# A change to a kernel

A Trainium2 kernel in Tile. Each change is traced through the code before it is run; then its result is given, and at the end why.

## The inputs

From the reference program:

~~~python
D_MODEL = 1024
BATCH = 1
SEQ = 1024
DEPTH = 2
N_MIXERS = 3
CHUNK = 128
NORM_EPS = 1e-6
OUT_SCALE = 0.5
SSD_EXPAND = 2
SSD_DI = SSD_EXPAND * D_MODEL
SSD_HEADDIM = 64
SSD_HEADS = SSD_DI // SSD_HEADDIM
SSD_GROUPS = 8
SSD_STATE = 128
SSD_CONV = 4
SSD_CONV_DIM = SSD_DI + 2 * SSD_GROUPS * SSD_STATE
SSD_IN = SSD_DI + SSD_CONV_DIM + SSD_HEADS
DT_MIN = 0.001
DT_MAX = 0.1
RET_HEADS = 4
RET_DK = D_MODEL // RET_HEADS
RET_DV = 2 * RET_DK
RET_DVTOT = RET_HEADS * RET_DV
RET_THETA = 10000.0
RET_IN = 2 * RET_HEADS * RET_DK + 2 * RET_DVTOT
DSA_HEADS = 16
DSA_HEADDIM = 64
DSA_KV_HEADS = 4
DSA_GQA = DSA_HEADS // DSA_KV_HEADS
DSA_WIDTH = DSA_HEADS * DSA_HEADDIM
IDX_HEADS = 16
IDX_DIM = 64
TOPK_MAX = 256
Q_BLOCK = 128
ROPE_THETA = 500000.0
ROPE_FRACTION = 4
DSA_SPLITS = (DSA_WIDTH, DSA_KV_HEADS * DSA_HEADDIM, DSA_KV_HEADS * DSA_HEADDIM,
              DSA_WIDTH, IDX_HEADS * IDX_DIM, IDX_DIM, IDX_HEADS)
DSA_IN = sum(DSA_SPLITS)
def setup_inputs(seed: int = 0) -> dict:
    key = jax.random.key(seed)
    kx, k0, k1, k2, k3, kf = jax.random.split(key, 6)
    inputs = {
        "x": jax.random.normal(kx, (BATCH, SEQ, D_MODEL), jnp.float32),
        "positions": jnp.broadcast_to(jnp.arange(SEQ, dtype=jnp.int32), (BATCH, SEQ)),
    }
    inputs.update(_ssd_params(k0, "l0_"))
    inputs.update(_ret_params(k1, "l1_"))
    inputs.update(_dsa_params(k2, "l2_"))
    inputs.update(_ssd_params(k3, "l3_"))
    inputs["final_norm"] = _gain(kf, D_MODEL)
    return inputs
def setup_inputs(seed=0):
    import zlib
    import numpy as np
    out = dict(_drawn_inputs(seed))
    spreads = {}
    factors = {'l0_norm': 3.88,
     'l0_conv_b': 3.863,
     'l0_d_skip': 8.0,
     'l0_gnorm': 5.79,
     'l1_norm': 5.175,
     'l1_gnorm': 8.0,
     'final_norm': 2.702}
    for name, (base, spread) in spreads.items():
        noise = np.random.default_rng([zlib.crc32(name.encode()), seed]).standard_normal(out[name].shape)
        drawn = base * np.exp(spread * noise) if base else spread * noise
        out[name] = __import__('jax').numpy.asarray(drawn.astype(out[name].dtype))
    for name, factor in factors.items():
        out[name] = (out[name] * factor).astype(out[name].dtype)
    return out
~~~

## The kernel

This version passes the check below. Parts that the changes do not touch are left out, as marked.

~~~python
import math
from contextlib import ExitStack
from fractions import Fraction
import numpy as np
import concourse.bacc as bacc
import concourse.bass as bass
import concourse.tile as tile
from concourse import mybir
from concourse.bass_utils import run_bass_kernel_spmd
F32 = mybir.dt.float32
F32R = mybir.dt.float32r
I32 = mybir.dt.int32
# ... lines 13 to 16 left out
P = 128
T = 1024
D = 1024
KT = D // P
NC = T // P
HALF = 512
EPS = 1e-6
SSD_G = 8
SSD_H = 32
SSD_HD = 64
RH = 4
DV = 512
MAGIC = 12582912.0
RSQRT_SEED = float(0x5F3759DF)
VO = dict(n0=0, gn0=8, n1=24, gn1=32, fn=48, dsk=56, cw=72, dtb=232, alog=233)
NV = 265
CO = dict(ident=0, ones=128, tri=256, rowq=384, rowk=416, inv=448)
NCONST = 449
# ... lines 35 to 39 left out
    for _ in range(count):
# ... lines 41 to 52 left out
def merge(*seqs):
    gens = [[iter(g), n, 0] for g, n in seqs]
    while gens:
        gens.sort(key=lambda e: (e[2] + 0.5) / e[1])
        e = gens[0]
        try:
            next(e[0])
            e[2] += 1
        except StopIteration:
            gens.pop(0)
def take(gen, n):
    for _ in range(n):
# ... lines 65 to 70 stand in the diff
def split(nc, hi, lo, src):
    nc.scalar.copy(hi, src)
    nc.vector.tensor_tensor(lo, src, hi.bitcast(F32), ALU.subtract)
class WStream:
    def __init__(self, nc, cx, srcs, ahead, name, pools=None):
        self.nc, self.cx, self.srcs, self.ahead, self.name = nc, cx, srcs, ahead, name
        self.pools = pools or [(cx.gp, 2)]
        self.ring = [pl for pl, n in self.pools for _ in range(n)]
        self.ready, self.next = [], 0
    def prep(self):
        i = self.next
# ... lines 82 to 88 stand in the diff
        hi = pool.tile([P, 1024], F32R, tag="whi", bufs=n, name=f"{self.name}h{i}")
        lo = pool.tile([P, 1024], F32R, tag="wlo", bufs=n, name=f"{self.name}l{i}")
        split(nc, hi, lo, raw)
        self.ready.append((hi, lo))
        self.next += 1
    def get(self):
        while len(self.ready) < 1 + self.ahead and self.next < len(self.srcs):
# ... lines 96 to 101 left out
class Layer0:
    def __init__(self, tc, cx):
        self.tc, self.cx, nc = tc, cx, tc.nc
        self.nc = nc
        con = cx.con
        self.es = ExitStack()
        self.ps = self.es.enter_context(tc.tile_pool(name="ps0", bufs=1, space=PSUM))
        self.sb = self.es.enter_context(tc.tile_pool(name="sb0", bufs=1, side="right"))
        self.ident = con[:, CO["ident"] : CO["ident"] + P]
        self.ones = con[:, CO["ones"] : CO["ones"] + P]
        self.tri = con[:, CO["tri"] : CO["tri"] + P]
        idx = {"dt": 48}
        for g in range(SSD_G):
            for j in range(2):
                idx[("z", g, j)] = 2 * g + j
                idx[("x", g, j)] = 16 + 2 * g + j
            idx[("B", g)] = 32 + g
            idx[("C", g)] = 40 + g
        self.steps = [["dt", ("B", 0), ("C", 0), ("x", 0, 0), ("x", 0, 1)]]
        for g in range(SSD_G):
            nxt = [("B", g + 1), ("C", g + 1), ("x", g + 1, 0), ("x", g + 1, 1)] if g + 1 < SSD_G else []
            self.steps.append(nxt + [("z", g, 0), ("z", g, 1)])
# ... lines 124 to 160 stand in the diff
        for k in range(KT):
            ks = slice(k * P, (k + 1) * P)
            mm3(self.nc, pt, w[0][:, ks], w[1][:, ks], self.hh[k][:, sl], self.hl[k][:, sl], k == 0, k == KT - 1)
        return pt
# ... lines 165 to 178 stand in the diff
        pt = cx.mm_tile("dtt")
        for c in range(NC):
            nc.tensor.transpose(
                pt[:, c * SSD_H : (c + 1) * SSD_H], self.dtT[:, c * P : (c + 1) * P], ident[:SSD_H, :SSD_H]
# ... lines 183 to 189 stand in the diff
        nc.scalar.activation(e, e, AF.Exp, scale=-1.0)
        nc.vector.tensor_scalar(u, e, 1.0, None, ALU.add)
        nc.scalar.activation(l, u, AF.Ln)
        nc.vector.tensor_scalar(a, u, -1.0, None, ALU.add)
        nc.vector.tensor_tensor(e, e, a, ALU.subtract)
        nc.vector.reciprocal(u, u)
        nc.vector.tensor_tensor(e, e, u, ALU.mult)
        nc.vector.tensor_tensor(l, l, e, ALU.add)
# ... lines 198 to 207 left out
        pw = cx.mm_tile("ptot")
        nc.tensor.matmul(pw[:, :W], self.ones, a, start=True, stop=True)
        self.acum, self.cdb, self.wde, self.dth = small("acum"), small("cdb"), small("wde"), small("dth")
        nc.vector.tensor_copy(self.acum, pc[:, :W])
        nc.scalar.activation(self.cdb, pw[:, :W], AF.Exp)
        nc.vector.tensor_tensor(e, pw[:, :W], self.acum, ALU.subtract)
        nc.scalar.activation(e, e, AF.Exp)
        nc.vector.tensor_scalar(self.dth, dt, 0.5, None, ALU.mult)
# ... lines 216 to 222 stand in the diff
        acd = cx.dram.tile([NC * SSD_H, P], F32, name="acd")
        for i in range(2):
            nc.sync.dma_start(acd[i * P : (i + 1) * P, :], acT[:, i * P : (i + 1) * P])
        self.acd = (acd.tensor, acd.offset)
        self.dsk2 = self.tile([P, 16], "dsk2", 1, "dsk2")
        nc.vector.tensor_scalar(self.dsk2, vec[:, VO["dsk"] : VO["dsk"] + 16], 0.5, None, ALU.mult)
        self.mask4 = self.tile([P, P], "mask4", 1, "mask4")
        nc.vector.tensor_scalar(self.mask4, self.tri, 0.25, None, ALU.mult)
        yield
    def conv_unit(self, s):
        nc, cx = self.nc, self.cx
# ... lines 234 to 255 stand in the diff
        nc = self.nc
        g, j = s[1:]
        ws = self.ws.get()
        w = self.tile([P, T], "w", 2, f"w{g}_{j}")
        for h in range(2):
# ... lines 261 to 268 stand in the diff
        for s in lst:
            if s == "dt":
                yield from self.dt_unit()
            elif s[0] == "z":
                yield from self.z_unit(s)
            else:
                yield from self.conv_unit(s)
    def load_decay(self, g, q):
        nc, st = self.nc, self.S[g]
# ... lines 278 to 280 left out
        acb = self.tile([P, 4, 4, P], "acb", 2, f"acb{g}_{q}")
# ... lines 282 to 289 left out
        for h in range(4):
            j, hh = divmod(h, 2)
# ... lines 292 to 300 left out
    def front(self, g, c):
        nc, st, ident = self.nc, self.S[g], self.ident
        BT, CT, X = st[("B",)], st[("C",)], [st[("x", 0)], st[("x", 1)]]
# ... lines 304 to 311 left out
        col = c * SSD_H + g * 4
# ... lines 313 to 315 left out
        nc.vector.tensor_tensor(hv(xdt), hv(pa[:, :256]), bc(self.dth), ALU.mult)
        xde = bn = None
        if c < NC - 1:
            xde = self.tile([P, 256], "xde", 2, f"xde{g}_{c}")
            nc.vector.tensor_tensor(hv(xde), hv(pa[:, :256]), bc(self.wde), ALU.mult)
            bn = self.tile([P, P], "bn", 2, f"bn{g}_{c}")
            nc.scalar.copy(bn, pa[:, 2 * P : 3 * P])
        cbm = self.tile([P, P], "cbm", 2, f"cbm{g}_{c}")
# ... lines 324 to 333 stand in the diff
        nc, st = self.nc, self.S[g]
        CT, X, yT = st[("C",)], [st[("x", 0)], st[("x", 1)]], st["yT"]
        xdt, xde, bn, m = fr
        state = st.get("state")
        q, cc = divmod(c, 4)
        cs = slice(c * P, (c + 1) * P)
        col = c * SSD_H + g * 4
        py = self.ps.tile([P, 512], F32, tag="py", bufs=2, name=f"py{g}_{c}")
# ... lines 342 to 356 left out
        if state is not None:
            tof = self.tile([P, 2, P], "tof", 2, f"tof{g}_{c}")
            nc.vector.tensor_tensor(
                tof, py[:, 2 * P :].rearrange("p (j l) -> p j l", j=2), st["eab", q][:, cc], ALU.mult
            )
            for j in range(2):
                nc.gpsimd.tensor_tensor(yT[j][:, cs], yT[j][:, cs], tof[:, j], ALU.add)
# ... lines 364 to 370 stand in the diff
                hv = lambda t: t.rearrange("p (h d) -> p h d", h=4)
                cd = self.cdb[:, col : col + 4].unsqueeze(2).to_broadcast([P, 4, 64])
                nc.gpsimd.tensor_tensor(hv(s2), hv(state), cd, ALU.mult)
                nc.vector.tensor_tensor(s2, s2, pst, ALU.add)
            st["state"] = s2
    def ssd(self, g):
        st = self.S[g]
        st["yT"] = [self.tile([P, T], "yT", 4, f"yT{g}_{j}") for j in range(2)]
# ... lines 379 to 387 left out
    def norm(self, g, lo, hi):
        nc, cx, st = self.nc, self.cx, self.S[g]
        yT, n, sl = st["yT"], hi - lo, slice(lo, hi)
        for j in range(2):
            nc.vector.tensor_tensor(yT[j][:, sl], yT[j][:, sl], st[("z", j)][:, sl], ALU.mult)
        yield
        sq = [self.tile([P, T], "acc", 2, f"nsq{g}_{j}_{lo}") for j in range(2)]
        for j in range(2):
# ... lines 396 to 402 stand in the diff
            nc.tensor.matmul(pn, self.ones, sq[0][:, bs], start=True, stop=True)
            nc.scalar.activation(rs[:, bs], pn, AF.Ln, scale=1.0 / 256, bias=cx.eps4)
        nc.scalar.activation(rs[:, :n], rs[:, :n], AF.Exp, scale=-0.5)
        for j in range(2):
            gcol = VO["gn0"] + 2 * g + j
            nc.vector.scalar_tensor_tensor(
                yT[j][:, sl], yT[j][:, sl], cx.vec[:, gcol : gcol + 1], rs[:, :n], ALU.mult, ALU.mult
            )
            nc.sync.dma_start(cx.ysp[2 * g + j][:, sl], yT[j][:, sl])
# ... lines 412 to 423 stand in the diff
        for g in range(SSD_G - 1):
            lst = self.steps[g + 1]
            gens = [(self.ssd(g), 9), (self.units(lst), 2 * len(lst))]
            if g:
                gens.append((self.norm(g - 1, 0, T), 4))
            merge(*gens)
# ... lines 430 to 438 stand in the diff
        self.tc, self.cx, self.nc = tc, cx, tc.nc
        self.ws = WStream(
            tc.nc, cx, [wsrc[d][i] for _ in range(2) for d in range(KT) for i in range(2)], 1, name
# ... lines 442 to 460 stand in the diff
        nc, cx = self.nc, self.cx
        for h in range(2):
            for d in range(KT):
                pt = cx.mm_tile(f"{self.name}p{h}_{d}")
                for i in range(2):
                    w = self.ws.get()
                    for kk in range(8):
                        k = 8 * i + kk
                        if kk % 2 == 0:
                            for a in range(k // 2, min(k // 2 + 2, 8)):
                                if h or a < 7 or k == 14:
                                    self.load(h, a)
                        hi, lo = self.ys[h, k // 2]
# ... lines 474 to 492 stand in the diff
        self.cos = sb.tile([P, T], F32, name="cosT")
        self.sin = sb.tile([P, T], F32, name="sinT")
    def half(self, h):
        nc, cx = self.nc, self.cx
        sl = slice(h * HALF, (h + 1) * HALF)
        t = lambda n: self.tmp.tile([P, HALF], F32, tag=n, bufs=1, name=f"{n}{h}")
        ang, na, nb, r = t("ra"), t("rn"), t("rm"), t("rr")
        nc.sync.dma_start(r.bitcast(I32), cx.pos[:, sl].to_broadcast([P, HALF]))
        nc.vector.tensor_copy(ang, r.bitcast(I32))
        nc.vector.tensor_scalar(ang, ang, cx.con[:, CO["inv"] : CO["inv"] + 1], None, ALU.mult)
        c = [float(x) for x in two_pi_parts(6, 10)]
        big = 2048.0
        nc.vector.tensor_scalar(na, ang, 1.0 / (2 * math.pi * big), MAGIC, ALU.mult, ALU.add)
        nc.vector.tensor_scalar(na, na, MAGIC, big, ALU.subtract, ALU.mult)
        step = lambda n, v, src: nc.vector.scalar_tensor_tensor(r, n, -v, src, ALU.mult, ALU.add)
        src = ang
        for i in range(6):
            step(na, c[i], src)
            src = r
        yield
        nc.vector.tensor_scalar(nb, r, 1.0 / (2 * math.pi), MAGIC, ALU.mult, ALU.add)
        nc.vector.tensor_scalar(nb, nb, MAGIC, None, ALU.subtract)
        order = [(na, 0), (na, 1), (na, 2), (nb, 0), (na, 3), (na, 4), (nb, 2), (na, 5), (na, 6), (nb, 4), (na, 7),
                 (na, 8), (na, 9), (nb, 6)]
        src = ang
        for n, i in order:
            step(n, c[i] if n is na else c[i] + c[i + 1], src)
            src = r
            if i == 2:
                yield
        lim = 3.1415925
        nc.vector.tensor_scalar(r, r, lim, -lim, ALU.min, ALU.max)
        nc.scalar.activation(self.sin[:, sl], r, AF.Sin)
        nc.scalar.activation(r, r, AF.Abs)
# ... lines 527 to 581 stand in the diff
        self.sb = self.es.enter_context(tc.tile_pool(name="sbL", bufs=1, reuse_waits="tile"))
        self.gB = self.es.enter_context(tc.tile_pool(name="gB", bufs=1, reuse_waits="tile"))
        seq = []
        for h in range(RH):
            seq += [cx.w1qk[4 * h + i] for i in range(4)]
            seq += [cx.w1g[4 * h + i] for i in range(4)]
            seq += [cx.w1v[4 * h + i] for i in range(4)]
        self.ws = WStream(self.nc, cx, seq, 1, "w1", [(cx.gp, 2), (self.gB, 3)])
    def tile(self, shape, tag, bufs, name, dt=F32):
        return self.sb.tile(shape, dt, tag=tag, bufs=bufs, name=name)
    def qk_unit(self, hd, which, dst):
        nc = self.nc
        w = [self.ws.get(), self.ws.get()]
        for h in range(2):
            sl = slice(h * HALF, (h + 1) * HALF)
            pp = []
            for j in range(2):
                pt = self.cx.mm_tile(f"{which}{hd}_{h}_{j}")
                for k in range(KT):
                    ks = slice(k * P, (k + 1) * P)
                    ht = self.h[h, k]
                    mm3(nc, pt, w[j][0][:, ks], w[j][1][:, ks], ht[:, 0, :], ht[:, 1, :], k == 0, k == KT - 1)
                pp.append(pt)
                if j == 0:
                    yield
# ... lines 607 to 613 stand in the diff
            dst.append(o)
            yield
    def block(self, ws, t, name):
        pt = self.cx.mm_tile(name)
        h, i = divmod(t, 4)
        ts = slice(i * P, (i + 1) * P)
        for k in range(KT):
            ht = self.h[h, k]
            w = ws[k // 2]
            ns = slice((k % 2) * HALF, (k % 2 + 1) * HALF)
            mm3(self.nc, pt, ht[:, 0, ts], ht[:, 1, ts], w[0][:, ns], w[1][:, ns], k == 0, k == KT - 1)
# ... lines 625 to 631 stand in the diff
        yield from self.qk_unit(hd, "k", K)
        ws = [self.ws.get() for _ in range(4)]
        for t in range(NC):
            for pt in self.block(ws, t, f"g{hd}_{t}"):
                if pt is not None:
                    sg = self.tile([P, DV], "sg", 9, f"sg{hd}_{t}")
                    nc.scalar.activation(sg, pt, AF.Silu, scale=self.rnat[:, t : t + 1])
                    G.append(sg)
                yield
        ws = [self.ws.get() for _ in range(4)]
        def v_block(t):
            for pt in self.block(ws, t, f"v{hd}_{t}"):
                if pt is not None:
                    vh = self.tile([P, DV], "vh", 2, f"vh{hd}_{t}", F32R)
                    vl = self.tile([P, DV], "vl", 2, f"vl{hd}_{t}", F32R)
                    r = self.rnat[:, t : t + 1]
                    nc.scalar.activation(vh, pt, AF.Copy, scale=r)
                    nc.vector.scalar_tensor_tensor(vl, pt, r, vh.bitcast(F32), ALU.mult, ALU.subtract)
                    V[t] = (vh, vl)
                yield
        yield from v_block(0)
        fr = self.front(hd, 0, Q, K)
        st = {}
        for c in range(NC):
            nxt = v_block(c + 1) if c + 1 < NC else iter(())
            if next(nxt, 0) is None:
                yield
            nf = self.front(hd, c + 1, Q, K) if c + 1 < NC else None
# ... lines 660 to 665 stand in the diff
        h, i = divmod(c, 4)
        cs = slice(i * P, (i + 1) * P)
        kt, qt = K[h], Q[h]
        rowk = cx.con[:, CO["rowk"] + hd * NC + c : CO["rowk"] + hd * NC + c + 1]
        pk = self.ps.tile([P, 512], F32, tag="pk", bufs=1, name=f"pk{hd}_{c}")
        kn = None
        if c < NC - 1:
# ... lines 673 to 685 left out
        sl = self.tile([P, P], "sl", 2, f"sl{hd}_{c}", F32R)
# ... lines 687 to 694 left out
    def back(self, hd, c, fr, V, G, st):
        nc, cx = self.nc, self.cx
# ... lines 697 to 701 left out
        if c:
            sh, sl = st["S"]
            for j in range(2):
                mm3(nc, po, qs[0][:, j, :], qs[1][:, j, :], sh[:, j, :], sl[:, j, :], False, j == 1)
        if c < NC - 1:
            pS = self.ps.tile([P, 2, DV], F32, tag="S", bufs=1, name=f"pS{hd}_{c}")
# ... lines 708 to 713 left out
            sl = self.tile([P, 2, DV], "Sl", 1, f"Sl{hd}_{c}", F32R)
# ... lines 715 to 725 left out
        nc.scalar.activation(o2, po, AF.Square, scale=rowq, accum_out=ss)
# ... lines 727 to 730 left out
        for _ in range(3):
            nc.vector.scalar_tensor_tensor(t, y, hv, y, ALU.mult, ALU.mult)
            nc.vector.scalar_tensor_tensor(y, t, 1.5, y, ALU.add, ALU.mult)
        nc.vector.tensor_tensor(y, y, rowq, ALU.mult)
        nc.vector.scalar_tensor_tensor(o2, po, y, G[c], ALU.mult, ALU.mult)
        pr = self.ps.tile([P, 4, P], F32, tag="pr", bufs=1, name=f"pr{hd}_{c}")
        for i in range(4):
            nc.tensor.transpose(pr[:, i, :], o2[:, i * P : (i + 1) * P], self.ident)
        oT = self.tile([P, 4, P], "oT", 2, f"oT{hd}_{c}")
        gn = cx.vec[:, VO["gn1"] + 4 * hd : VO["gn1"] + 4 * hd + 4]
# ... lines 741 to 773 stand in the diff
    cx.xT, cx.w0, cx.pos = aps["xT"], aps["w0"], aps["pos"]
    cx.w1qk, cx.w1g, cx.w1v = aps["w1qk"], aps["w1g"], aps["w1v"]
    with ExitStack() as es:
        cpool = es.enter_context(tc.tile_pool(name="cpool", bufs=1))
        cx.gp = es.enter_context(tc.tile_pool(name="gp", bufs=1))
# ... lines 779 to 829 stand in the diff
    out = {}
    out["xT"] = np.ascontiguousarray(g["x"][0].T).reshape(KT, P, T)
    out["pos"] = np.ascontiguousarray(g["positions"])
    w = g["l0_w_in"].reshape(KT, P, -1)
    wp = np.zeros((49, P, KT, P), f)
    wp[:48] = w[:, :, :6144].reshape(KT, P, 48, P).transpose(2, 1, 0, 3)
    wp[48, :, :, :SSD_H] = w[:, :, 6144:].transpose(1, 0, 2)
# ... lines 837 to 862 left out
    con = np.zeros((P, NCONST), f)
# ... lines 864 to 875 left out
def kernel(**inputs):
    arrays = pack(inputs)
    nc = bacc.Bacc("TRN2", target_bir_lowering=False, num_devices=1)
    aps = {
        k: nc.dram_tensor(k, a.shape, mybir.dt.from_np(a.dtype), kind="ExternalInput").ap()
        for k, a in arrays.items()
    }
    aps["outT"] = nc.dram_tensor("outT", (KT, P, T), F32, kind="ExternalOutput").ap()
# ... lines 884 to 888 left out
    outT = r.results[0]["outT"].reshape(D, T)
    return np.ascontiguousarray(outT.T)[None]
~~~

## The check

Each version is built for the chip and then run in the instruction-level simulator with its race detector on. The run must end, and the outputs must be finite and agree with the reference within bounds. A version can fail by a data race, a semaphore race, a deadlock, NaN or inf, wrong values, a read of memory that it has not written, or a refusal by the build. The simulator fills memory that was never written with NaN and refuses most reads of bytes that still belong to an earlier tile. Tile gives a tile its slot at its first write; tiles of one tag take their slots in the order in which the code first writes them, while other ready work may be reordered; a deadlock over slots is found when the kernel is built. The race detector takes semaphore waits and drains, with what follows from them, as order. Queue order serves between TensorE's matmuls and transposes, except in the row-tile case below; on another engine it does not order a compute instruction's write after an earlier compute instruction's read, whatever the distance. It also counts as data races, when nothing orders them, two engines on one PSUM bank and 32-partition quadrant, reads included; two matmuls from different row tiles of one tiling mode into one bank and quadrant; and two Pool instructions in which different Q7 cores both read or both write the same 16 partitions, the cores being counted from each operand's start partition. A wait on an engine's compute instruction covers its earlier compute instructions. Most reads of SBUF or PSUM bytes last written under another tensor's name are refused, padding included.

## Change 1, to the kernel above

~~~diff
--- before.py
+++ after.py
@@ -65,6 +65,9 @@
         if next(gen, StopIteration) is StopIteration:
             return
         yield
+def chain(*gens):
+    for g in gens:
+        yield from g
 def drain(gen):
     for _ in gen:
         pass
@@ -82,7 +85,7 @@
         if i >= len(self.srcs):
             return
         nc = self.nc
-        raw = self.cx.gp.tile([P, 1024], F32, tag="raw", bufs=3, name=f"{self.name}r{i}")
+        raw = self.cx.gp.tile([P, 1024], F32, tag="raw", bufs=self.cx.rawb, name=f"{self.name}r{i}")
         nc.sync.dma_start(raw, self.srcs[i])
         pool = self.ring[i % len(self.ring)]
         n = self.ring.count(pool)
@@ -124,37 +127,46 @@
         seq = [s for st in self.steps for s in st]
         self.ws = WStream(nc, cx, [cx.w0[idx[s]] for s in seq], 1, "w0")
         self.S = [dict() for _ in range(SSD_G)]
+        self.rstd = self.tile([P, T], "rstd", 1, "rstd0")
     def tile(self, shape, tag, bufs, name):
         return self.sb.tile(shape, F32, tag=tag, bufs=bufs, name=name)
+    def xtile(self, name):
+        return self.cx.xs.tile([P, T + 3], F32, tag="xs", bufs=8, name=name)
     def load_x(self):
         nc, cx = self.nc, self.cx
-        self.xr = [self.tile([P, T + 3], "xs", 8, f"xr{k}") for k in range(KT)]
-        for h in range(2):
-            sl = slice(h * HALF, (h + 1) * HALF)
-            for k in range(KT):
-                (nc.sync if k % 2 else nc.scalar).dma_start(self.xr[k][:, sl], cx.xT[k][:, sl])
+        self.xr = [self.tile([P, T], "yT", 4, f"xr{k}") for k in range(4)]
+        for i in range(2):
+            t = self.tile([P, 2, T], "acb", 2, f"xr{4 + 2 * i}")
+            self.xr += [t[:, 0, :], t[:, 1, :]]
         self.hh = [cx.act.tile([P, T], F32R, tag="act", bufs=16, name=f"hh{k}") for k in range(KT)]
         self.hl = [cx.act.tile([P, T], F32R, tag="act", bufs=16, name=f"hl{k}") for k in range(KT)]
-    def normalise(self, h):
+    def split_x(self, h):
         nc, cx = self.nc, self.cx
         sl = slice(h * HALF, (h + 1) * HALF)
-        acc = None
         for k in range(KT):
-            sq = self.tile([P, HALF], "acc", 2, f"sq{h}_{k}")
-            nc.scalar.activation(sq, self.xr[k][:, sl], AF.Square)
-            if acc is not None:
-                nc.vector.tensor_tensor(sq, sq, acc, ALU.add)
-            acc = sq
-        pst = cx.mm_tile(f"st{h}")
-        nc.tensor.matmul(pst, self.ones, acc, start=True, stop=True)
-        rstd = self.tile([P, HALF], "th", 1, f"rstd{h}")
-        nc.scalar.activation(rstd, pst, AF.Ln, scale=1.0 / D, bias=cx.eps)
-        nc.scalar.activation(rstd, rstd, AF.Exp, scale=-0.5)
+            (nc.sync if k % 2 else nc.scalar).dma_start(self.xr[k][:, sl], cx.xT[k][:, sl])
         for k in range(KT):
             xs = self.xr[k][:, sl]
             gain = cx.vec[:, VO["n0"] + k : VO["n0"] + k + 1]
-            nc.vector.scalar_tensor_tensor(xs, xs, gain, rstd, ALU.mult, ALU.mult)
-            split(nc, self.hh[k][:, sl], self.hl[k][:, sl], xs)
+            nc.scalar.activation(self.hh[k][:, sl], xs, AF.Copy, scale=gain)
+            nc.vector.scalar_tensor_tensor(
+                self.hl[k][:, sl], xs, gain, self.hh[k][:, sl].bitcast(F32), ALU.mult, ALU.subtract
+            )
+    def stats(self, h):
+        nc, cx = self.nc, self.cx
+        sl = slice(h * HALF, (h + 1) * HALF)
+        for k in range(KT):
+            nc.scalar.activation(self.xr[k][:, sl], self.xr[k][:, sl], AF.Square)
+        n = KT
+        while n > 1:
+            n //= 2
+            for k in range(n):
+                eng = nc.vector if k % 2 == 0 else nc.gpsimd
+                eng.tensor_tensor(self.xr[k][:, sl], self.xr[k][:, sl], self.xr[k + n][:, sl], ALU.add)
+        pst = cx.mm_tile(f"st{h}")
+        nc.tensor.matmul(pst, self.ones, self.xr[0][:, sl], start=True, stop=True)
+        nc.scalar.activation(self.rstd[:, sl], pst, AF.Ln, scale=1.0 / D, bias=cx.eps)
+        nc.scalar.activation(self.rstd[:, sl], self.rstd[:, sl], AF.Exp, scale=-0.5)
     def project(self, w, h, name):
         pt = self.cx.mm_tile(name)
         sl = slice(h * HALF, (h + 1) * HALF)
@@ -165,14 +177,15 @@
     def dt_unit(self):
         nc, cx, vec = self.nc, self.cx, self.cx.vec
         w = self.ws.get()
-        self.dtT = self.tile([P, T], "yT", 4, "dtT")[:SSD_H]
+        self.dtT = self.tile([P, T], "w", 2, "dtT")[:SSD_H]
         for h in range(2):
             pt = self.project(w, h, f"dt{h}")
+            yield
+            sl = slice(h * HALF, (h + 1) * HALF)
+            nc.vector.tensor_tensor(self.dtT[:, sl], pt[:SSD_H], self.rstd[:SSD_H, sl], ALU.mult)
             nc.scalar.activation(
-                self.dtT[:, h * HALF : (h + 1) * HALF], pt[:SSD_H], AF.Identity,
-                bias=vec[:SSD_H, VO["dtb"] : VO["dtb"] + 1],
+                self.dtT[:, sl], self.dtT[:, sl], AF.Identity, bias=vec[:SSD_H, VO["dtb"] : VO["dtb"] + 1]
             )
-            yield
     def decay(self):
         nc, cx, vec, ident = self.nc, self.cx, self.cx.vec, self.ident
         W = NC * SSD_H
@@ -183,7 +196,7 @@
             )
         small = lambda nm: self.tile([P, W], nm, 1, nm)
         temp = lambda tag, nm: self.tile([P, W], tag, 2, nm)
-        dt = small("dt")
+        dt = temp("tof", "dt")
         e, u, l, a = temp("xdt", "t_e"), temp("xdt", "t_u"), temp("xde", "t_l"), temp("xde", "t_a")
         nc.scalar.activation(e, pt[:, :W], AF.Abs)
         nc.vector.tensor_scalar(dt, pt[:, :W], 0.0, None, ALU.max)
@@ -216,7 +229,7 @@
         nc.vector.scalar_tensor_tensor(self.wde, dt, 0.125, e, ALU.mult, ALU.mult)
         yield
         ptt = cx.mm_tile("pacT")
-        acT = self.tile([P, 2 * P], "acT", 1, "acT")
+        acT = self.tile([P, 2 * P], "tof", 2, "acT")
         for i in range(2):
             nc.tensor.transpose(ptt[:, i * P : (i + 1) * P], self.acum[:, i * P : (i + 1) * P], ident)
         nc.vector.tensor_copy(acT, ptt[:, : 2 * P])
@@ -234,22 +247,22 @@
         g = s[1]
         ci = 2 * g + s[2] if s[0] == "x" else (16 + g if s[0] == "B" else 24 + g)
         w = self.ws.get()
-        pre = self.tile([P, T + 3], "xs", 8, f"pre{ci}")
+        pre = self.xtile(f"pre{ci}")
         nc.gpsimd.memset(pre[:, :3], 0.0)
         for h in range(2):
             pt = self.project(w, h, f"ip{ci}_{h}")
-            nc.scalar.copy(pre[:, 3 + h * HALF : 3 + (h + 1) * HALF], pt)
+            sl = slice(h * HALF, (h + 1) * HALF)
             if h == 0:
                 yield
+            nc.vector.tensor_tensor(pre[:, 3 + h * HALF : 3 + (h + 1) * HALF], pt, self.rstd[:, sl], ALU.mult)
         cw = lambda j: cx.vec[:, VO["cw"] + ci * 5 + j : VO["cw"] + ci * 5 + j + 1]
         acc = self.tile([P, T], "acc", 2, f"acc{ci}")
         nc.scalar.activation(acc, pre[:, 3 : 3 + T], AF.Identity, scale=cw(3), bias=cw(4))
         for j in range(3):
             nc.vector.scalar_tensor_tensor(acc, pre[:, j : j + T], cw(j), acc, ALU.mult, ALU.add)
-        th = self.tile([P, T], "th", 1, f"th{ci}")
-        nc.scalar.activation(th, acc, AF.Tanh, scale=0.5)
         o = pre[:, 3 : 3 + T]
-        nc.vector.scalar_tensor_tensor(o, th, 1.0, acc, ALU.add, ALU.mult)
+        nc.scalar.activation(o, acc, AF.Tanh, scale=0.5)
+        nc.vector.scalar_tensor_tensor(o, o, 1.0, acc, ALU.add, ALU.mult)
         self.S[g][(s[0],) + tuple(s[2:])] = o
         yield
     def z_unit(self, s):
@@ -261,8 +274,9 @@
             pt = self.project(ws, h, f"z{g}_{j}_{h}")
             sl = slice(h * HALF, (h + 1) * HALF)
             th = self.tile([P, HALF], "th", 1, f"tz{g}{j}{h}")
-            nc.scalar.activation(th, pt, AF.Tanh, scale=0.5)
-            nc.vector.scalar_tensor_tensor(w[:, sl], th, 1.0, pt, ALU.add, ALU.mult)
+            nc.vector.tensor_tensor(w[:, sl], pt, self.rstd[:, sl], ALU.mult)
+            nc.scalar.activation(th, w[:, sl], AF.Tanh, scale=0.5)
+            nc.vector.scalar_tensor_tensor(w[:, sl], th, 1.0, w[:, sl], ALU.add, ALU.mult)
             yield
         self.S[g][("z", j)] = w
     def units(self, lst):
@@ -324,10 +338,10 @@
         nc.vector.tensor_tensor(cbm, pa[:, 3 * P :], self.mask4, ALU.mult)
         m = st["acb", q][:, cc]
         for h in range(4):
-            nc.vector.tensor_scalar(
-                m[:, h, :], m[:, h, :], self.acum[:, col + h : col + h + 1], 0.0, ALU.subtract, ALU.min
+            nc.scalar.activation(
+                m[:, h, :], m[:, h, :], AF.Relu, scale=-1.0, bias=self.acum[:, col + h : col + h + 1]
             )
-        nc.scalar.activation(m, m, AF.Exp)
+        nc.scalar.activation(m, m, AF.Exp, scale=-1.0)
         nc.vector.tensor_tensor(m, m, cbm[:, None, :].to_broadcast([P, 4, P]), ALU.mult)
         return xdt, xde, bn, m
     def back(self, g, c, fr):
@@ -364,7 +378,7 @@
         if c < NC - 1:
             pst = self.ps.tile([P, 256], F32, tag="pst", bufs=1, name=f"pst{g}_{c}")
             nc.tensor.matmul(pst, bn, xde, start=True, stop=True)
-            s2 = self.tile([P, 256], "S", 3, f"S{g}_{c}")
+            s2 = self.tile([P, 256], "S", 2, f"S{g}_{c}")
             if state is None:
                 nc.vector.tensor_copy(s2, pst)
             else:
@@ -396,7 +410,7 @@
             nc.scalar.activation(sq[j][:, :n], yT[j][:, sl], AF.Square)
         nc.gpsimd.tensor_tensor(sq[0][:, :n], sq[0][:, :n], sq[1][:, :n], ALU.add)
         yield
-        rs = self.tile([P, T], "th", 1, f"nrs{g}_{lo}")
+        rs = sq[1]
         for b in range(n // HALF):
             bs = slice(b * HALF, (b + 1) * HALF)
             pn = cx.mm_tile(f"pn{g}_{lo}_{b}")
@@ -412,12 +426,15 @@
         yield
     def run(self, tail):
         self.load_x()
-        first = self.units(["dt"])
-        second = self.units([("B", 0)])
-        self.normalise(0)
+        first, second = self.units(["dt"]), self.units([("B", 0)])
+        self.split_x(0)
+        self.nc.scalar.dma_start(self.cx.con, self.cx.con_src)
         next(first)
         next(second)
-        self.normalise(1)
+        self.stats(0)
+        self.split_x(1)
+        next(first)
+        self.stats(1)
         drain(first)
         drain(second)
         merge((self.decay(), 3), (self.units(self.steps[0][2:]), 6))
@@ -430,9 +447,9 @@
         g = SSD_G - 1
         s = self.ssd(g)
         merge((take(s, 5), 5), (self.units(self.steps[g + 1]), 4), (self.norm(g - 1, 0, T), 4))
-        drain(self.norm(g, 0, HALF))
-        merge((s, 4), (tail, 4))
-        drain(self.norm(g, HALF, T))
+        merge((take(s, 2), 2), (self.norm(g, 0, HALF), 3), (take(tail, 1), 1))
+        merge((s, 2), (take(tail, 3), 3))
+        merge((self.norm(g, HALF, T), 3), (tail, 4))
         self.es.close()
 class OutProj:
     def __init__(self, tc, cx, wsrc, ysrc, name, slots, early, evac):
@@ -442,19 +459,16 @@
         )
         self.ysrc, self.name, self.slots, self.early, self.evac = ysrc, name, slots, early, evac
         self.ys = {}
-        self.pending = []
-        self.open = False
-    def load(self, h, i, pool=None, tag=None, bufs=None):
+    def load(self, h, i, slots=None):
         nc, cx = self.nc, self.cx
         if (h, i) in self.ys:
             return
-        if pool is None:
-            pool, tag, bufs = self.slots
-        raw = cx.gp.tile([P, 2, HALF], F32, tag="raw", bufs=3, name=f"{self.name}yr{h}_{i}")
+        hs, ls = slots or [self.slots(i)] * 2
+        raw = cx.gp.tile([P, 2, HALF], F32, tag="raw", bufs=cx.rawb, name=f"{self.name}yr{h}_{i}")
         for j in range(2):
             nc.sync.dma_start(raw[:, j, :], self.ysrc[2 * i + j][:, h * HALF : (h + 1) * HALF])
-        hi = pool.tile([P, 2, HALF], F32R, tag=tag, bufs=bufs, name=f"{self.name}yh{h}_{i}")
-        lo = pool.tile([P, 2, HALF], F32R, tag=tag, bufs=bufs, name=f"{self.name}yl{h}_{i}")
+        hi = hs[0].tile([P, 2, HALF], F32R, tag=hs[1], bufs=hs[2], name=f"{self.name}yh{h}_{i}")
+        lo = ls[0].tile([P, 2, HALF], F32R, tag=ls[1], bufs=ls[2], name=f"{self.name}yl{h}_{i}")
         split(nc, hi, lo, raw)
         self.ys[h, i] = (hi, lo)
     def gen(self):
@@ -474,19 +488,11 @@
                         ks = slice(kk * P, (kk + 1) * P)
                         mm3(nc, pt, w[0][:, ks], w[1][:, ks], hi[:, k % 2, :], lo[:, k % 2, :], k == 0, k == 15)
                     if i == 1:
-                        if self.open:
-                            self.evac(h, d, pt)
-                        else:
-                            self.pending.append((h, d, pt))
-                    if h == 0 and i == 1 and d >= KT - 3 and self.early is not None:
-                        a = d - (KT - 3)
-                        if a < self.early[2] // 2:
-                            self.load(1, a, *self.early)
+                        self.evac(h, d, pt)
+                        a = d - (KT - 1 - len(self.early))
+                        if h == 0 and 0 <= a < len(self.early):
+                            self.load(1, a, self.early[a])
                     yield
-    def opened(self):
-        self.open = True
-        for p in self.pending:
-            self.evac(*p)
 class Rope:
     def __init__(self, tc, cx, sb, tmp):
         self.nc, self.cx, self.tmp = tc.nc, cx, tmp
@@ -527,55 +533,49 @@
         nc.scalar.activation(self.cos[:, sl], r, AF.Sin, scale=-1.0, bias=cx.halfpi)
         yield
 class Layer1:
-    def __init__(self, tc, cx, hpool, rope):
-        self.tc, self.cx, self.nc, self.rope = tc, cx, tc.nc, rope
-        self.hpool = hpool
+    def __init__(self, tc, cx):
+        self.tc, self.cx, self.nc = tc, cx, tc.nc
         self.ident = cx.con[:, CO["ident"] : CO["ident"] + P]
         self.ones = cx.con[:, CO["ones"] : CO["ones"] + P]
         self.tri = cx.con[:, CO["tri"] : CO["tri"] + P]
-        self.h = {}
-        self.rnat = hpool.tile([P, NC], F32, name="rnat")
-    def take_h(self, tmp):
-        nc, cx = self.nc, self.cx
-        acc = {}
-        def evac(h, d, pt):
-            sl = slice(h * HALF, (h + 1) * HALF)
-            res = tmp.tile([P, HALF], F32, tag="res", bufs=3, name=f"res{h}_{d}")
-            nc.sync.dma_start(res, cx.xT[d][:, sl])
-            nc.vector.tensor_tensor(res, res, pt, ALU.add)
-            nc.sync.dma_start(cx.h1d[d][:, sl], res)
-            gain = cx.vec[:, VO["n1"] + d : VO["n1"] + d + 1]
-            ht = self.hpool.tile([P, 2, HALF], F32R, tag="h1", bufs=16, name=f"h1_{h}_{d}")
-            nc.scalar.activation(ht[:, 0, :], res, AF.Copy, scale=gain)
-            nc.vector.scalar_tensor_tensor(
-                ht[:, 1, :], res, gain, ht[:, 0, :].bitcast(F32), ALU.mult, ALU.subtract
-            )
-            self.h[h, d] = ht
-            sq = tmp.tile([P, HALF], F32, tag="sq", bufs=2, name=f"hsq{h}_{d}")
-            nc.scalar.activation(sq, res, AF.Square)
-            if d:
-                nc.vector.tensor_tensor(sq, sq, acc[h], ALU.add)
-            acc[h] = sq
-            if d == KT - 1:
-                self.stats(h, sq, tmp)
-        return evac
-    def stats(self, h, sq, tmp):
+        self.h, self.acc = {}, {}
+    def take_h(self, h, d, pt):
         nc, cx = self.nc, self.cx
         sl = slice(h * HALF, (h + 1) * HALF)
+        res = cx.tp.tile([P, HALF], F32, tag="res", bufs=2, name=f"res{h}_{d}")
+        nc.sync.dma_start(res, cx.xT[d][:, sl])
+        nc.vector.tensor_tensor(res, res, pt, ALU.add)
+        nc.sync.dma_start(cx.h1d[d][:, sl], res)
+        gain = cx.vec[:, VO["n1"] + d : VO["n1"] + d + 1]
+        pool, tag = (cx.xs, "xs") if h == 0 else (self.hpool, "h1")
+        ht = pool.tile([P, 2, HALF], F32R, tag=tag, bufs=8, name=f"h1_{h}_{d}")
+        nc.scalar.activation(ht[:, 0, :], res, AF.Copy, scale=gain)
+        nc.vector.scalar_tensor_tensor(ht[:, 1, :], res, gain, ht[:, 0, :].bitcast(F32), ALU.mult, ALU.subtract)
+        self.h[h, d] = ht
+        sq = cx.tp.tile([P, HALF], F32, tag="sq", bufs=2, name=f"hsq{h}_{d}")
+        nc.scalar.activation(sq, res, AF.Square)
+        if d:
+            nc.vector.tensor_tensor(sq, sq, self.acc[h], ALU.add)
+        self.acc[h] = sq
+    def stats(self, h):
+        nc, cx = self.nc, self.cx
+        sl = slice(h * HALF, (h + 1) * HALF)
+        rs = self.acc[h]
         pst = cx.mm_tile(f"hst{h}")
-        nc.tensor.matmul(pst, self.ones, sq, start=True, stop=True)
-        rs = tmp.tile([P, HALF], F32, tag="sq", bufs=2, name=f"hrs{h}")
+        nc.tensor.matmul(pst, self.ones, rs, start=True, stop=True)
         nc.scalar.activation(rs, pst, AF.Ln, scale=1.0 / D, bias=cx.eps)
         nc.scalar.activation(rs, rs, AF.Exp, scale=-0.5)
         for t in (self.rope.cos, self.rope.sin):
             nc.vector.tensor_tensor(t[:, sl], t[:, sl], rs, ALU.mult)
+        yield
         pt = cx.mm_tile(f"hrt{h}")
         for i in range(4):
             nc.tensor.transpose(pt[:, i * P : (i + 1) * P], rs[:, i * P : (i + 1) * P], self.ident)
         nc.vector.tensor_copy(
             self.rnat[:, 4 * h : 4 * h + 4], pt.rearrange("p (i l) -> p i l", i=4)[:, :, 0]
         )
-    def start(self, pools):
+        yield
+    def start(self):
         tc, cx = self.tc, self.cx
         self.es = ExitStack()
         self.ps = self.es.enter_context(tc.tile_pool(name="psL", bufs=1, space=PSUM))
@@ -607,7 +607,7 @@
             o = self.tile([P, 2, HALF], which, 2, f"{which}r{hd}_{h}")
             cos, sin = self.rope.cos[:, sl], self.rope.sin[:, sl]
             for j in range(2):
-                t1 = self.tile([P, HALF], "rt", 3, f"rt{which}{hd}{h}{j}")
+                t1 = self.cx.tp.tile([P, HALF], F32, tag="res", bufs=2, name=f"rt{which}{hd}{h}{j}")
                 nc.vector.tensor_tensor(o[:, j, :], pp[j], cos, ALU.mult)
                 nc.vector.tensor_tensor(t1, pp[1 - j], sin, ALU.mult)
                 nc.vector.tensor_tensor(o[:, j, :], o[:, j, :], t1, ALU.add if j else ALU.subtract)
@@ -625,7 +625,7 @@
             if k == 3:
                 yield None
         yield pt
-    def head(self, hd, last):
+    def head(self, hd, tail=None):
         nc, cx = self.nc, self.cx
         Q, K, G, V = [], [], [], {}
         yield from self.qk_unit(hd, "q", Q)
@@ -660,6 +660,8 @@
             self.back(hd, c, fr, V, G, st)
             fr = nf
             drain(nxt)
+            if tail is not None and c >= NC - 2:
+                drain(take(tail, 2))
             yield
     def front(self, hd, c, Q, K):
         nc, cx, ident = self.nc, self.cx, self.ident
@@ -741,33 +743,36 @@
         nc.vector.tensor_tensor(oT, pr, gn.unsqueeze(2).to_broadcast([P, 4, P]), ALU.mult)
         for i in range(4):
             nc.sync.dma_start(cx.osp[4 * hd + i][:, c * P : (c + 1) * P], oT[:, i, :])
-def final_evac(tc, cx, tmp, outT):
-    nc = tc.nc
-    ones = cx.con[:, CO["ones"] : CO["ones"] + P]
-    acc, keep = {}, {}
-    def evac(h, d, pt):
+class Final:
+    def __init__(self, tc, cx, sb, outT):
+        self.nc, self.cx, self.sb, self.outT = tc.nc, cx, sb, outT
+        self.acc, self.keep = {}, {}
+        self.ones = cx.con[:, CO["ones"] : CO["ones"] + P]
+    def evac(self, h, d, pt):
+        nc, cx = self.nc, self.cx
         sl = slice(h * HALF, (h + 1) * HALF)
-        res = tmp.tile([P, HALF], F32, tag="h2", bufs=12, name=f"h2_{h}_{d}")
-        nc.sync.dma_start(res, cx.h1d[d][:, sl])
-        nc.vector.tensor_tensor(res, res, pt, ALU.add)
-        keep[h, d] = res
-        sq = tmp.tile([P, HALF], F32, tag="sq", bufs=3, name=f"fsq{h}_{d}")
-        nc.scalar.activation(sq, res, AF.Square)
+        r = self.sb.tile([P, HALF], F32, tag="sg", bufs=9, name=f"h2_{h}_{d}")
+        nc.sync.dma_start(r, cx.h1d[d][:, sl])
+        nc.vector.tensor_tensor(r, r, pt, ALU.add)
+        self.keep[h, d] = r
+        sq = cx.tp.tile([P, HALF], F32, tag="sq", bufs=2, name=f"fsq{h}_{d}")
+        nc.scalar.activation(sq, r, AF.Square)
         if d:
-            nc.vector.tensor_tensor(sq, sq, acc[h], ALU.add)
-        acc[h] = sq
-        if d == KT - 1:
-            pst = cx.mm_tile(f"fst{h}")
-            nc.tensor.matmul(pst, ones, sq, start=True, stop=True)
-            rs = tmp.tile([P, HALF], F32, tag="rs", bufs=2, name=f"frs{h}")
-            nc.scalar.activation(rs, pst, AF.Ln, scale=1.0 / D, bias=cx.eps)
-            nc.scalar.activation(rs, rs, AF.Exp, scale=-0.5)
-            for k in range(KT):
-                r = keep[h, k]
-                gain = cx.vec[:, VO["fn"] + k : VO["fn"] + k + 1]
-                nc.vector.scalar_tensor_tensor(r, r, gain, rs, ALU.mult, ALU.mult)
-                (nc.sync if k % 2 else nc.scalar).dma_start(outT[k][:, sl], r)
-    return evac
+            nc.vector.tensor_tensor(sq, sq, self.acc[h], ALU.add)
+        self.acc[h] = sq
+    def norm(self, h):
+        nc, cx = self.nc, self.cx
+        sl = slice(h * HALF, (h + 1) * HALF)
+        pst = cx.mm_tile(f"fst{h}")
+        nc.tensor.matmul(pst, self.ones, self.acc[h], start=True, stop=True)
+        rs = cx.tp.tile([P, HALF], F32, tag="res", bufs=2, name=f"frs{h}")
+        nc.scalar.activation(rs, pst, AF.Ln, scale=1.0 / D, bias=cx.eps)
+        nc.scalar.activation(rs, rs, AF.Exp, scale=-0.5)
+        for k in range(KT):
+            r = self.keep[h, k]
+            gain = cx.vec[:, VO["fn"] + k : VO["fn"] + k + 1]
+            nc.vector.scalar_tensor_tensor(r, r, gain, rs, ALU.mult, ALU.mult)
+            (nc.sync if k % 2 else nc.scalar).dma_start(self.outT[k][:, sl], r)
 def body(tc, aps):
     nc = tc.nc
     cx = Ctx()
@@ -779,51 +784,57 @@
         cx.dram = es.enter_context(tc.tile_pool(name="dram", bufs=1, space=DRAM))
         cx.mm = es.enter_context(tc.tile_pool(name="mm", bufs=1, space=PSUM))
         cx.mm_tile = lambda name: cx.mm.tile([P, HALF], F32, tag="mm", bufs=3, name=name)
+        cx.tp = es.enter_context(tc.tile_pool(name="tp", bufs=1))
+        cx.rawb = 2
         cx.vec = cpool.tile([P, NV], F32, name="vec")
         cx.con = cpool.tile([P, NCONST], F32, name="con")
-        nc.scalar.dma_start(cx.con, aps["con"])
-        nc.scalar.dma_start(cx.vec, aps["vec"])
-        for nm, v in (("eps", EPS), ("eps4", 4 * EPS), ("halfpi", math.pi / 2)):
-            t = cpool.tile([P, 1], F32, name=nm)
-            nc.gpsimd.memset(t, v)
-            setattr(cx, nm, t)
+        nc.sync.dma_start(cx.vec, aps["vec"])
+        cx.con_src = aps["con"]
+        cst = cpool.tile([P, 3], F32, name="cst")
+        for i, (nm, v) in enumerate((("eps", EPS), ("eps4", 4 * EPS), ("halfpi", math.pi / 2))):
+            nc.gpsimd.memset(cst[:, i : i + 1], v)
+            setattr(cx, nm, cst[:, i : i + 1])
         cx.ysp = [cx.dram.tile([P, T], F32, name=f"ysp{k}") for k in range(16)]
         cx.osp = [cx.dram.tile([P, T], F32, name=f"osp{k}") for k in range(16)]
         cx.h1d = [cx.dram.tile([P, T], F32, name=f"h1d{k}") for k in range(KT)]
+        cx.xs = es.enter_context(tc.tile_pool(name="xs", bufs=1, side="right"))
         act_es = ExitStack()
         cx.act = act_es.enter_context(tc.tile_pool(name="actp", bufs=1))
         l0 = Layer0(tc, cx)
-        op0 = OutProj(tc, cx, aps["w0o"], cx.ysp, "o0", (cx.act, "act", 16), None, None)
+        l1 = Layer1(tc, cx)
+        op0 = OutProj(tc, cx, aps["w0o"], cx.ysp, "o0", lambda i: (cx.act, "act", 16), [], l1.take_h)
         g0 = op0.gen()
-        l0.run(take(g0, 4))
+        l0.run(take(g0, 6))
         hpool = es.enter_context(tc.tile_pool(name="hp", bufs=1, side="right", reuse_waits="tile"))
-        rope_pool = es.enter_context(tc.tile_pool(name="rope", bufs=1, side="right", reuse_waits="tile"))
         with tc.tile_pool(name="tmp0", bufs=1, side="right", reuse_waits="tile") as tmp:
-            rope = Rope(tc, cx, rope_pool, tmp)
-            l1 = Layer1(tc, cx, hpool, rope)
-            op0.evac = l1.take_h(tmp)
-            op0.early = (tmp, "early", 4)
-            def tables():
-                for h in range(2):
-                    yield from rope.half(h)
-            op0.opened()
-            drain_rope = tables()
-            merge((take(g0, 10), 10), (drain_rope, 6))
+            l1.hpool = hpool
+            l1.rnat = hpool.tile([P, NC], F32, name="rnat")
+            l1.rope = rope = Rope(tc, cx, hpool, tmp)
+            slot = (tmp, "early", 4)
+            op0.early = [(slot, slot)] * 2
+            merge((take(g0, 12), 12), (chain(rope.half(0), rope.half(1)), 6))
+            merge((take(g0, 4), 4), (l1.stats(0), 2))
             drain(g0)
         act_es.close()
-        l1.start(None)
-        for hd in range(RH - 1):
-            drain(l1.head(hd, False))
-        op1 = OutProj(tc, cx, aps["w1o"], cx.osp, "o1", (hpool, "h1", 16), None, None)
+        l1.start()
+        hd = l1.head(0)
+        merge((take(hd, 3), 3), (l1.stats(1), 2))
+        drain(hd)
+        for i in range(1, RH - 1):
+            drain(l1.head(i))
+        fin = Final(tc, cx, l1.sb, aps["outT"])
+        op1 = OutProj(
+            tc, cx, aps["w1o"], cx.osp, "o1", lambda i: (cx.xs, "xs", 8) if i < 4 else (hpool, "h1", 8),
+            [((l1.sb, "q", 2), (l1.sb, "k", 2))] * 2, fin.evac,
+        )
         g1 = op1.gen()
-        last = l1.head(RH - 1, True)
-        drain(last)
+        drain(l1.head(RH - 1, g1))
+        drain(take(g1, 14))
+        drain(take(g1, 2))
+        fin.norm(0)
+        drain(g1)
+        fin.norm(1)
         l1.es.close()
-        with tc.tile_pool(name="tmp1", bufs=1, reuse_waits="tile") as tmp:
-            op1.evac = final_evac(tc, cx, tmp, aps["outT"])
-            op1.early = (tmp, "early", 6)
-            op1.opened()
-            drain(g1)
 def pack(i):
     f = np.float32
     g = {k: np.asarray(v) for k, v in i.items()}
~~~

### Trace

1. Diff in order.
- `chain` helper; `raw` takes `cx.rawb` (2, was 3).
- Layer 0: new `rstd`; `xs` moves to its own right-side pool, 8 slots. `xr` borrows `yT` and `acb`. `normalise` becomes `split_x` and `stats`.
- dt, conv and z units multiply by `rstd`. `dtT` uses tag `w`; `dt` and `acT` use `tof`.
- Conv tanh goes in place, the mask becomes Relu, `S` has 2 slots, `norm` reuses `sq[1]`, and `run` has new merges.
- OutProj: per-index slots, and `early` is a list.
- Layer 1: `take_h`, generator `stats`, `rt` in tag `res`, and a tail in `head`.
- `Final` uses `sg`, `sq` and `res`. `body` moves pools, loads and step counts.

2. Start of `run`. Is `con` or `rstd` read before it is written? `split_x(0)` needs only `vec`, loaded in `body`. The `con` DMA precedes `stats(0)`, the first reader of `ones`. `next(first)` and `next(second)` stop at yields after the h=0 projection, before any `rstd` read. `stats(0)` writes columns 0:512, and the second `next(first)` reads them. `stats(1)` precedes both drains, which read 512:1024. Every reader has its writer.

3. PSUM tag `mm`, 3 slots. Live at `stats(0)`: dt0, ipB_0, st0, which is three. dt0 is read in the next trip before dt1 is written. At `stats(1)`: ipB_0, dt1, st1. It fits.

4. Arithmetic. `hh = Copy(x*gain)` and `hl = x*gain - hh`, so the projection lacks rstd, a per-token column factor. dt gets `pt*rstd` and then the bias; conv gets it before the taps; z before tanh. The tree adds 4, 2, then 1 tiles, leaving the sum in `xr[0]`. Gpsimd touches only SBUF, all 128 partitions from partition 0. The mask: `relu(acum-m)` then `exp(-)` equals `exp(min(m-acum,0))`. In conv, all shifted reads of `pre` precede the tanh that writes `o`. Values hold.

5. Borrowed slots. `xr` takes four `yT` tiles of 4096 bytes and two `acb` tiles of [P,2,T], 8192 bytes, equal to [4,4,128] floats. Their last readers are in `stats(1)`, before `ssd` and `load_decay`. `dtT` takes one of two `w` slots and is read in `decay`, before z units. `dt` and `acT` are both 256 wide in `tof`, two slots. `S` needs the old and new state, two slots.

6. Does `rs = sq[1]` in `norm` lock tag `acc`? Both slots are held across a yield, so a conv `acc` may be written in code before the third step frees them. That step needs `pn` from `mm`. The intervening conv tiles in `mm` are read into `pre` before `acc` is needed, so they free without it. No cycle. `sq[1]` is consumed by the Pool add before Ln overwrites it, an ordered dependency that Tile tracks.

7. The tail of layer 0, `take(g0, 6)`. Step 1 runs beside `norm(7,0,HALF)` and loads indices 0 to 4, so rows from groups 0 to 4. Step 2 comes after that merge is exhausted and loads index 7, group 7, columns 0:512, already stored. Steps 5 and 6 need only the first half. `take_h` makes h1_0_0 to h1_0_2 in `xs`, where four tiles of group 7 may be live: seven of eight. Byte size 4096 fits a 4108-byte slot.

8. Op0 after `run`. 6+12 = 18 steps: h=0 takes 16, and h=1 d=0 is done. Rope yields 3+3 and is exhausted first, so `cos` and `sin` exist before `stats(0)`. The merge order is g0, stats, g0, g0, stats, g0. The second g0 trip asks for hsq1_1 while hsq0_7 (as `rs`) and hsq1_0 hold both `sq` slots. Does it stall for ever? hsq0_7 frees at the transposes of `hrt0`, written later; these need `mm` after o0p1_2, whose matmuls need only weights and `ys`. hst0 is free after Ln and o0p1_1 after its add. The ready work can go ahead, so no cycle.

9. `stats(1)` with head 0: order hd, stats, hd, stats, hd. The first read of `cos` columns 512: comes in the fourth head trip, after the scaling. The sum `hsq1_7` stays in `tp`, which outlives `tmp0`.

10. Op1 tail. At c=6, v_block(7) is drained before the take, so no later reader of the h1 tiles in `xs` or `h1` remains. Loads take 4*2 = 8 in `xs` and 8 in `h1`. Osp columns 0:512 come from c=0..3 of heads 0 to 3. The first `h2` tile finds `sg` with nine slots and eight G tiles, six already read. Early pairs use `q` and `k` at d=5,6, after the head. The sizes match.

11. Final counts: 4+14+2 = 20, so h=1 d=0 and d=1 are evacuated in code before `fin.norm(0)`. h2_1_1 is the tenth `sg` tile of nine, and fsq1_1 the third live in `sq`. Does norm(0) depend on them? It needs fsq0_7, `fst0` and `frs0`. `mm` holds o1p1_1 stalled, o1p1_0 already added into h2_1_0 (ninth slot), so a slot is free. `res` has slots. Nothing in norm(0) reads h2_1_1, so it runs and releases `h2_0_*`. Tight, yet acyclic.

12. Space in layer 0, padded to 32 bytes. Constants 1088+1824+32 = 2944; gp 24576; tp 8192; xs 8*4128 = 33024; act 65536: 134272. sb0: rstd 4096, yT 16384, acb 16384, w 8192, acc 8192, th 2048, four smalls 4096, mask and dsk2 576, xdt, xde, tof and S 2048 each, bn and cbm 2048: 70208. Sum 204480 of about 212,800. The `eab` allocation is left out; [4,2,128] floats in two slots adds 8192, giving 212672, within by less than 200 bytes. Any further hidden tag cannot be checked. The tmp0 phase is 68736+40992+65536+24576 = 199840.

13. Weighing. The riskiest places are the tenth `sg` tile, closed by norm(0) depending on nothing behind it, and the margin of less than 200 bytes, which rests on unprinted lines. No ordering or value fault was found. The forecast is a pass, with the refusal for space or a slot deadlock as the remaining risk.

Verdict before the run: it passes the check (chance of passing: 77 in 100).

### Result

The version passed the check.

## Why change 1 passed

A near version produced NaN or inf:

~~~text
NonfiniteError: ysp14_90 has 65536 nan elements, 100%
~~~

From that version to this one:

~~~diff
--- before.py
+++ after.py
@@ -448,5 +448,6 @@
         s = self.ssd(g)
         merge((take(s, 5), 5), (self.units(self.steps[g + 1]), 4), (self.norm(g - 1, 0, T), 4))
-        merge((s, 4), (self.norm(g, 0, HALF), 4), (take(tail, 4), 4))
+        merge((take(s, 2), 2), (self.norm(g, 0, HALF), 3), (take(tail, 1), 1))
+        merge((s, 2), (take(tail, 3), 3))
         merge((self.norm(g, HALF, T), 3), (tail, 4))
         self.es.close()
~~~

The delicate place is the hand-over of group 7 through DRAM. The second trip of `g0` reaches `load(0, 7)` at `k == 14` and reads columns 0:512 of `ysp14` and `ysp15`. Those columns are stored only in the third trip of `norm(g, 0, HALF)`.

In the near version, `merge((s, 4), (self.norm(g, 0, HALF), 4), (take(tail, 4), 4))` gives three equal keys. The order is therefore s, norm, tail, tail, norm, s. The second tail trip is written before the third norm trip, so nothing has stored `ysp14` when it is read. The message fits: 65536 = 128 × 512 elements, 100% of the half tile read, on a `ysp14` tensor.

This version gives the tail one trip in `merge((take(s, 2), 2), (self.norm(g, 0, HALF), 3), (take(tail, 1), 1))`. That trip loads indices 0 to 4, or `ysp0` to `ysp9`, stored by earlier groups. `merge` runs every generator out, so both stores are in the code before `merge((s, 2), (take(tail, 3), 3))` loads index 7. The old kernel had `drain(self.norm(g, 0, HALF))` for this.

The rule comes from the code and the check: Tile orders a read only after writes already traced, and unwritten memory is NaN.

On a chip. No chip run of this version is shown, and a pass in the simulator leaves that open.

The trace in hindsight. Step 7 decided it: one trip on indices 0 to 4, then index 7 after the merge is exhausted.

Step 8 is false in "Rope yields 3+3". `order` holds index 2 twice, in `(na, 2)` and `(nb, 2)`, so each half yields four times, 4+4. Nor is rope exhausted first: `take(g0, 12)` ends at key 12.5/12, before rope's seventh trip at 6.5/6. `merge` still exhausts both before `l1.stats(0)`.

Step 10 is false in "six already read". `self.back` for c=6 precedes `drain(take(tail, 2))`, so seven G tiles are read.

Step 12 rested on a guessed `eab` size; its margin of less than 200 bytes is not confirmed, but the build's acceptance settles space. The pass also settles the slot doubts of steps 6, 8 and 11. Step 13 ranked other places as riskier than the one the near version broke.

To carry over. When generators that hand data over through DRAM are interleaved by weights, run the merge by hand and check that the trip that stores each tile is traced before the trip that loads it.
